# A change to a kernel

A Trainium2 kernel in raw Bass for eight cores. Each change is traced through the code before it is run; then its result is given, and at the end why.

## The inputs

From the reference program:

~~~python
D_MODEL = 1024
BATCH = 8
SEQ = 4096
DEPTH = 1
HEAD_DIM = 64
DIL_GROUPS = ((128, 1), (512, 4), (2048, 16))
DIL_HEADS = 4
DIL_WIDTH = len(DIL_GROUPS) * DIL_HEADS * HEAD_DIM
DIL_OUT = DIL_HEADS * HEAD_DIM
SWA_Q_HEADS = 16
SWA_KV_HEADS = 2
SWA_REP = SWA_Q_HEADS // SWA_KV_HEADS
SWA_WINDOW = 128
SWA_Q_WIDTH = SWA_Q_HEADS * HEAD_DIM
SWA_KV_WIDTH = SWA_KV_HEADS * HEAD_DIM
N_ALIBI_HEADS = SWA_Q_HEADS + len(DIL_GROUPS) * DIL_HEADS
ATTN_BLOCK = 128
SPLIT_SIZES = (DIL_WIDTH, DIL_WIDTH, DIL_WIDTH, SWA_Q_WIDTH, SWA_KV_WIDTH, SWA_KV_WIDTH, D_MODEL, D_MODEL)
SPLIT_POINTS = tuple(sum(SPLIT_SIZES[:i + 1]) for i in range(len(SPLIT_SIZES) - 1))
IN_COLS = sum(SPLIT_SIZES)
N_EXPERTS = 32
TOP_K = 4
D_FF = 1024
SWIGLU_LIMIT = 7.0
SWIGLU_ALPHA = 1.702
MOE_BLOCK = 128
LN_EPS = 1e-5
DEEPNORM_ALPHA = (2 * DEPTH) ** 0.25
DEEPNORM_BETA = (8 * DEPTH) ** -0.25
NEG_INF = -1e30
def setup_inputs(seed: int = 0) -> dict:
    key = jax.random.key(seed)
    ks = jax.random.split(key, 20)
    f32 = jnp.float32
    beta = DEEPNORM_BETA
    col_scale = jnp.concatenate([
        jnp.ones((2 * DIL_WIDTH,), f32), jnp.full((DIL_WIDTH,), beta, f32),
        jnp.ones((SWA_Q_WIDTH + SWA_KV_WIDTH,), f32), jnp.full((SWA_KV_WIDTH,), beta, f32),
        jnp.ones((2 * D_MODEL,), f32)])
    nrm = lambda k, shape: jax.random.normal(k, shape, f32)
    return {
        "x": nrm(ks[0], (BATCH, SEQ, D_MODEL)),
        "w_in": nrm(ks[1], (DEPTH, D_MODEL, IN_COLS)) * (D_MODEL ** -0.5) * col_scale,
        "sinks": 0.5 * nrm(ks[2], (DEPTH, SWA_Q_HEADS)),
        "w_proj_a": nrm(ks[3], (DEPTH, DIL_OUT, D_MODEL)) * (DIL_OUT ** -0.5),
        "w_proj_b": nrm(ks[4], (DEPTH, SWA_Q_WIDTH, D_MODEL)) * (SWA_Q_WIDTH ** -0.5),
        "w_out": nrm(ks[5], (DEPTH, D_MODEL, D_MODEL)) * (D_MODEL ** -0.5) * beta,
        "ln1_g": 1.0 + 0.05 * nrm(ks[6], (DEPTH, D_MODEL)),
        "ln1_b": 0.02 * nrm(ks[7], (DEPTH, D_MODEL)),
        "router_w": nrm(ks[8], (DEPTH, D_MODEL, N_EXPERTS)) * (D_MODEL ** -0.5),
        "router_b": 0.01 * nrm(ks[9], (DEPTH, N_EXPERTS)),
        "w_gate": nrm(ks[10], (DEPTH, N_EXPERTS, D_MODEL, D_FF)) * (D_MODEL ** -0.5),
        "b_gate": 0.02 * nrm(ks[11], (DEPTH, N_EXPERTS, D_FF)),
        "w_up": nrm(ks[12], (DEPTH, N_EXPERTS, D_MODEL, D_FF)) * (D_MODEL ** -0.5),
        "b_up": 0.02 * nrm(ks[13], (DEPTH, N_EXPERTS, D_FF)),
        "w_down": nrm(ks[14], (DEPTH, N_EXPERTS, D_FF, D_MODEL)) * (D_FF ** -0.5) * beta,
        "b_down": 0.02 * nrm(ks[15], (DEPTH, N_EXPERTS, D_MODEL)),
        "ln2_g": 1.0 + 0.05 * nrm(ks[16], (DEPTH, D_MODEL)),
        "ln2_b": 0.02 * nrm(ks[17], (DEPTH, D_MODEL)),
    }
~~~

## The kernel

This version passes the check below. Parts that the changes do not touch are left out, as marked.

~~~python
import numpy as np
from contextlib import ExitStack
import concourse.bass as bass
import concourse.mybir as mybir
from concourse.bass_utils import run_bass_kernel_spmd
F32 = mybir.dt.float32
BF16 = mybir.dt.bfloat16
I32 = mybir.dt.int32
U32 = mybir.dt.uint32
AF = mybir.ActivationFunctionType
ALU = mybir.AluOpType
AX = mybir.AxisListType
S = 4096
D = 1024
NT = S // 128
NCORES = 8
ALPHA = 2.0 ** 0.25
LN_EPS = 1e-5
NEG = -1.0e30
NE = 32
CAP = 640
NB = CAP // 128
SG = CAP // 2
NSLOT = NE * CAP
IN_COLS = 5632
C_AQ, C_AK, C_AV, C_BQ, C_BK, C_BV, C_GA, C_GB = 0, 768, 1536, 2304, 3328, 3456, 3584, 4608
SLOPES = [2.0 ** (-8.0 * (h + 1) / 28.0) for h in range(28)]
MASKS = [(127, 1), (128, 1), (128, 4), (128, 16)]
DIL = [1, 1, 4, 16]
def host_consts():
    ident = np.eye(128, dtype=np.float32)
    nd = np.zeros((128, 4, 256), dtype=np.float32)
    k = np.arange(128)[:, None]
    q = np.arange(256)[None, :]
    for m, (maxd, scale) in enumerate(MASKS):
        diff = q - k
        nd[:, m, :] = np.where((diff >= 0) & (diff <= maxd), -8.0 * scale * diff, NEG)
    return ident, nd.reshape(128, 4 * 256)
JOBS = []
for _i in range(6):
    JOBS += [(0, _i), (1 + _i % 3, _i // 3)]
JOBS += [(0, 6), (0, 7)]
NJ = len(JOBS)
# ... lines 44 to 68 stand in the diff
    nd = sum(16 for j in range(u // 16) if JOBS[j][0] > 0) + (u % 16 + 1 if JOBS[u // 16][0] > 0 else 0)
    return nd, u + 1 - nd
class Own:
    def __init__(self, sem):
        self.sem, self.n = sem, 0
    def mark(self, inst):
        inst.then_inc(self.sem, 1)
        self.n += 1
def build():
    nc = bass.Bass("TRN2", target_bir_lowering=False)
    x = nc.dram_tensor("x", [S, D], F32, kind="ExternalInput").ap()
    w_in = nc.dram_tensor("w_in", [D, IN_COLS], F32, kind="ExternalInput").ap()
    ident_d = nc.dram_tensor("ident", [128, 128], F32, kind="ExternalInput").ap()
    negd_d = nc.dram_tensor("negd", [128, 1024], F32, kind="ExternalInput").ap()
    sinkc_d = nc.dram_tensor("sinkc", [128, 16], F32, kind="ExternalInput").ap()
    out = nc.dram_tensor("out", [S, D], F32, kind="ExternalOutput").ap()
    o_d = nc.dram_tensor("o_scratch", [S, 1280], BF16, kind="ExternalOutput").ap()
    nd_d = nc.dram_tensor("nd_scratch", [S, 780], F32, kind="ExternalOutput").ap()
    w_in_v = w_in.rearrange("(dc p) c -> p dc c", p=128)
    wpa_d = nc.dram_tensor("w_proj_a", [256, D], F32, kind="ExternalInput").ap()
    wpb_d = nc.dram_tensor("w_proj_b", [D, D], F32, kind="ExternalInput").ap()
    wo_d = nc.dram_tensor("w_out", [D, D], F32, kind="ExternalInput").ap()
    lnp_d = nc.dram_tensor("lnp", [128, 4 * D], F32, kind="ExternalInput").ap()
    rw_d = nc.dram_tensor("router_w", [D, 32], F32, kind="ExternalInput").ap()
    rb_d = nc.dram_tensor("rb", [128, 32], F32, kind="ExternalInput").ap()
    cst_d = nc.dram_tensor("cst", [128, 320], F32, kind="ExternalInput").ap()
    wgate_d = nc.dram_tensor("w_gate", [32, D, D], F32, kind="ExternalInput").ap()
    wup_d = nc.dram_tensor("w_up", [32, D, D], F32, kind="ExternalInput").ap()
    wdown_d = nc.dram_tensor("w_down", [32, D, D], F32, kind="ExternalInput").ap()
    bgu_d = nc.dram_tensor("bgu", [128, 512], F32, kind="ExternalInput").ap()
    bdn_d = nc.dram_tensor("b_down", [32, D], F32, kind="ExternalInput").ap()
    y32_d = nc.dram_tensor("y32_scratch", [S, D], F32, kind="ExternalOutput").ap()
    xs_d = nc.dram_tensor("xs_scratch", [NSLOT, D], BF16, kind="ExternalOutput").ap()
    ys_d = nc.dram_tensor("ys_scratch", [NSLOT + 128, D], BF16, kind="ExternalOutput").ap()
    gs_d = nc.dram_tensor("gs_scratch", [NSLOT, 1], F32, kind="ExternalOutput").ap()
    gT_d = nc.dram_tensor("gT_scratch", [32, S], F32, kind="ExternalOutput").ap()
    es = ExitStack()
    with es:
        def sb(name, shape, dt, st=es):
            return st.enter_context(nc.sbuf_tensor("sb_" + name, shape, dt))
        def ps(name, shape, dt, st=es):
            return st.enter_context(nc.psum_tensor("ps_" + name, shape, dt))
        def sem(name):
            return es.enter_context(nc.semaphore(name))
        s_bar = sem("barrier")
        def barrier(e, k):
            e.drain().then_inc(s_bar, 1)
            e.wait_ge(s_bar, 5 * k)
        ident = sb("ident", [128, 128], F32)
        identb = sb("identb", [128, 128], BF16)
        esink = sb("esink", [128, 8, 2], F32)
        idx_all = sb("idx_all", [128, NT * 4], I32)
        gate_all = sb("gate_all", [128, NT * 4], F32)
        cst = sb("cst", [128, 320], F32)
        utri, ones_f, iota_e, ebase = cst[:, 0:128], cst[:, 128:256], cst[:, 256:288], cst[:, 288:320]
        W0 = sb("W0", [128, 8192], BF16)
        OT0 = sb("OT0", [128, 5120], BF16)
        XM = sb("XM", [128, 36864], BF16)
        xm = XM[:].rearrange("p (c t) -> p c t", c=8)
        xT, mT = xm[:, :, 512:S + 512], xm[:, :, 0:S]
        v_own = Own(sem("v_own"))
        a_own = Own(sem("a_own"))
        p_own = Own(sem("p_own"))
        NU = 16 * NJ
        with ExitStack() as p1:
            negd = sb("negd", [128, 4, 256], F32, p1)
            QT = [sb("QT%d" % i, [128, S + 128], BF16, p1) for i in range(2)]
            KT = [sb("KT0", [128, S], BF16, p1), OT0]
            V = [sb("V%d" % i, [128, NT, 2, 65], BF16, p1) for i in range(2)]
            wq = [sb("wq%d" % i, [128, 8, 128], BF16, p1) for i in range(2)]
            wk = [sb("wk%d" % i, [128, 8, 128], BF16, p1) for i in range(2)]
            wv = [sb("wv%d" % i, [128, 8, 128], BF16, p1) for i in range(2)]
            bias = [sb("bias%d" % i, [128, 2, 512], F32, p1) for i in range(2)]
            tmp = [sb("tmp%d" % i, [128, 2, 512], F32, p1) for i in range(2)]
            PT = [sb("PT%d" % i, [128, 2, 512], BF16, p1) for i in range(4)]
            ob = [sb("ob%d" % i, [128, 4, 2, 64], BF16, p1) for i in range(2)]
            raw = [sb("raw%d" % i, [128, 2, 2, 65], F32, p1) for i in range(3)]
            den = [sb("den%d" % i, [128, 2, 2], F32, p1) for i in range(2)]
# ... lines 147 to 160 stand in the diff
        d_ob = [sem("d_ob%d" % i) for i in range(2)]
        d_raw = [sem("d_raw%d" % i) for i in range(3)]
        d_nd = [sem("d_nd%d" % i) for i in range(2)]
        d_oc = [sem("d_oc%d" % i) for i in range(2)]
        s1_set, s1_esink, s1_bias = sem("s1_set"), sem("s1_esink"), sem("s1_bias")
        s0_tr, s0_ea, s0_ev = sem("s0_tr"), sem("s0_ea"), sem("s0_ev")
        s1_pj, s1_pja, s1_pjv = sem("s1_pj"), sem("s1_pja"), sem("s1_pjv")
        s1_sc, s1_add, s1_exp, s1_pv = sem("s1_sc"), sem("s1_add"), sem("s1_exp"), sem("s1_pv")
        s1_oa, s1_ov = sem("s1_oa"), sem("s1_ov")
        def width(g):
            return 384 if g == 3 else 512
        def sp_1(e):
            e.dma_start(out=ident[:], in_=ident_d).then_inc(d_ident, 16)
            e.dma_start(out=negd[:].rearrange("p m c -> p (m c)"), in_=negd_d).then_inc(d_negd, 16)
            e.dma_start(out=esink[:].rearrange("p a h -> p (a h)"), in_=sinkc_d).then_inc(d_sink, 16)
            for u in range(NU):
                j, t = u // 16, u % 16
                g, p = JOBS[j]
                nd, ns = outs(u)
                if g == 0 and t % 2 == 1:
                    i = ns // 2 - 1
                    e.wait_ge(s1_ov, ns)
                    e.dma_start(out=o_d[(t - 1) * 256:(t + 1) * 256, p * 128:(p + 1) * 128].rearrange("(n q) c -> q n c", q=128),
                                in_=ob[i % 2][:].rearrange("q n h c -> q n (h c)")).then_inc(d_ob[i % 2], 16)
                    if j == NJ - 1 and t == 7:
                        e.wait_ge(d_ob[0], 16 * 29)
                        e.wait_ge(d_oc[0], 16 * 5)
                        e.wait_ge(s1_sc, 16 * 12)
                        attn_in(e, 0)
                elif g > 0:
                    i = nd - 1
                    r = DIL[g]
                    nbs = NT // r
                    t0 = 2 * t // nbs + r * 128 * (2 * t % nbs)
                    rows = nd_d[t0:t0 + 255 * r + 1:r, (p * 3 + g - 1) * 130:(p * 3 + g) * 130]
                    e.wait_ge(s1_oa, nd)
                    e.dma_start(out=rows.rearrange("(n q) c -> q n c", q=128),
                                in_=raw[i % 3][:].rearrange("q n h c -> q n (h c)")).then_inc(d_raw[i % 3], 16)
            for i in range(2):
                e.wait_ge(d_ob[i], 16 * 32)
            for i in range(3):
# ... lines 202 to 214 stand in the diff
                        e.dma_start(out=wq[j % 2][:, :, h * 64:(h + 1) * 64], in_=w_in_v[:, :, c0:c0 + 64]).then_inc(d_wq[j % 2], 16)
                else:
# ... lines 217 to 225 stand in the diff
                g, p = JOBS[j]
                if j >= 2:
                    e.wait_ge(s1_add, 16 * (j - 1))
                for h in range(2):
                    for kb in range(2):
                        m = e.tensor_scalar(out=bias[j % 2][:, h, kb * 256:(kb + 1) * 256], in0=negd[:, g, :],
                                            scalar1=float(slopes_of(g, p)[h]), scalar2=None, op0=ALU.mult)
                m.then_inc(s1_bias, 1)
            def sums_in(i):
                pp, t = i // 8, i % 8
                if i == 0:
                    e.wait_ge(s0_tr, NT)
                if i % 8 == 0:
                    for k in range(3):
                        e.wait_ge(d_raw[k], 16 * 16 * (pp + 1))
                if i >= 2:
                    e.wait_ge(p_own.sem, combined[i - 2])
                e.dma_start(out=nd[i % 2][:].rearrange("q n g h c -> q n (g h c)"),
                            in_=nd_d[t * 512:(t + 1) * 512, pp * 390:(pp + 1) * 390].rearrange("(n q) c -> q n c", q=128)).then_inc(d_nd[i % 2], 16)
            def combine(i):
                pp, t = i // 8, i % 8
                b = nd[i % 2]
                e.wait_ge(d_nd[i % 2], 16 * (i // 2 + 1))
                p_own.mark(e.tensor_tensor(out=b[:, :, 0, :, :], in0=b[:, :, 0, :, :], in1=b[:, :, 1, :, :], op=ALU.add))
                e.wait_ge(p_own.sem, p_own.n)
                p_own.mark(e.tensor_tensor(out=b[:, :, 0, :, :], in0=b[:, :, 0, :, :], in1=b[:, :, 2, :, :], op=ALU.add))
                e.wait_ge(p_own.sem, p_own.n)
                if i >= 2:
                    e.wait_ge(d_oc[i % 2], 16 * (i // 2))
                p_own.mark(e.tensor_tensor(out=b[:, :, 0, :, 64], in0=b[:, :, 0, :, 64], in1=minus[:], op=ALU.pow))
                e.wait_ge(p_own.sem, p_own.n)
                p_own.mark(e.tensor_tensor(out=oc[i % 2][:], in0=b[:, :, 0, :, 0:64],
                                           in1=b[:, :, 0, :, 64:65].to_broadcast([128, 4, 2, 64]), op=ALU.mult))
                combined.append(p_own.n)
                e.wait_ge(p_own.sem, p_own.n)
                e.dma_start(out=o_d[t * 512:(t + 1) * 512, 1024 + pp * 128:1152 + pp * 128].rearrange("(n q) c -> q n c", q=128),
                            in_=oc[i % 2][:].rearrange("q n h c -> q n (h c)")).then_inc(d_oc[i % 2], 16)
            combined = []
            p_own.mark(e.memset(minus[:], -1.0))
            x_in(0)
            e.dma_start(out=wk[1][:], in_=w_in_v[:, :, C_BK:C_BK + 128]).then_inc(d_wk[1], 16)
            e.dma_start(out=wv[1][:], in_=w_in_v[:, :, C_BV:C_BV + 128]).then_inc(d_wv[1], 16)
            weights_in(0)
            x_in(1)
            for i in range(2):
                e.memset(V[i][:, :, :, 64:65], 1.0)
                m = e.memset(QT[i][:, S:S + 128], 0.0)
            m.then_inc(s1_set, 1)
# ... lines 274 to 282 stand in the diff
                for i in {8: (0, 1), 9: (2, 3), 10: (4, 5), 11: (6, 7)}.get(j, ()):
                    sums_in(i)
                    if i >= 1:
                        combine(i - 1)
                if j == 11:
                    combine(7)
            sums_in(8)
            for i in range(8, 16):
                if i + 1 < 16:
                    sums_in(i + 1)
                if i == 14:
                    first_weights(e)
                combine(i)
            for i in range(2):
# ... lines 297 to 309 stand in the diff
                kind, j, tg = GROUPS[n]
                if n >= 2:
                    if by_act(n - 2):
                        e.wait_ge(s1_pja, TAKEN[n - 2][0])
                    else:
                        e.wait_ge(s1_pjv, TAKEN[n - 2][1])
                d = 1 if j < 0 else j // 2 % 2
                nth = 1 if j < 0 else 1 + (j // 2) // 2 + (d == 1)
                if tg == 0:
                    if kind == "Q":
                        e.wait_ge(d_wq[j % 2], 16 * sum(2 if JOBS[x][0] == 0 else 1 for x in range(j % 2, j + 1, 2)))
                    elif kind in "kK":
                        e.wait_ge(d_wk[d], 16 * nth)
                    else:
                        e.wait_ge(d_wv[d], 16 * nth)
                if kind in "kQK":
                    w = wq[j % 2] if kind == "Q" else wk[d]
                    for dc in range(8):
                        m = e.matmul(out=pj[n % 2][:], lhsT=w[:, dc, :], rhs=xT[:, dc, tg * 512:(tg + 1) * 512],
                                     start=(dc == 0), stop=(dc == 7))
                else:
                    r = 1 if j < 0 else DIL[JOBS[j][0]]
                    nbs = NT // r
                    for k4 in range(4):
                        qb = tg * 4 + k4
                        t0 = qb // nbs + r * 128 * (qb % nbs)
                        for dc in range(8):
                            m = e.matmul(out=pj[n % 2][:, k4 * 128:(k4 + 1) * 128],
                                         lhsT=xT[:, dc, t0:t0 + 127 * r + 1:r], rhs=wv[d][:, dc, :],
                                         start=(dc == 0), stop=(dc == 7))
                m.then_inc(s1_pj, 1)
            def scores(u):
                j, t = u // 16, u % 16
                g = JOBS[j][0]
                Kb, Qb = KT[int(g > 0)], QT[j % 2]
                for kb in range(2):
                    kblk = 2 * t + kb
# ... lines 347 to 353 stand in the diff
                j, t = u // 16, u % 16
                g = JOBS[j][0]
                nbs = NT // DIL[g]
                Vb = V[int(g > 0)]
                e.wait_ge(s1_exp, u + 1)
                if u >= 2:
                    nd, ns = outs(u - 2)
                    if JOBS[(u - 2) // 16][0] > 0:
                        e.wait_ge(s1_oa, nd)
                    else:
                        e.wait_ge(s1_ov, ns)
                for q in range(2):
                    qb = 2 * t + q
                    for h in range(2):
                        if qb % nbs > 0:
                            P = PT[u % 4] if q == 1 else PT[(u - 1) % 4]
                            c0 = (1 - q) * 256 + 128
                            e.matmul(out=pO[u % 2][:, q, h, :], lhsT=P[:, h, c0:c0 + 128], rhs=Vb[:, qb - 1, h, :],
                                     start=True, stop=False)
# ... lines 373 to 400 stand in the diff
            kind, j, tg = GROUPS[n]
            r = 1 if j < 0 else DIL[JOBS[j][0]]
            d = int(j >= 0 and JOBS[j][0] > 0)
            if kind in "vV":
                return (V[d][:, tg * 4:(tg + 1) * 4, :, 0:64],
                        pj[n % 2][:].rearrange("p (k h c) -> p k h c", k=4, h=2))
            dst = QT[j % 2] if kind == "Q" else KT[d]
            if r == 1:
                return dst[:, tg * 512:(tg + 1) * 512], pj[n % 2][:]
            w = 512 // r
            return (dst[:, 0:S].rearrange("p (r m) -> p r m", r=r)[:, :, tg * w:(tg + 1) * w],
                    pj[n % 2][:].rearrange("p (m r) -> p r m", r=r))
        def act_1(e):
            def take(n):
                e.wait_ge(s1_pj, n + 1)
                dst, src = place_of(n)
                e.copy(out=dst, in_=src).then_inc(s1_pja, 1)
            def turned(tg):
# ... lines 419 to 425 stand in the diff
                if nd > 3:
                    e.wait_ge(d_raw[(nd - 1) % 3], 16 * ((nd - 1) // 3))
# ... lines 428 to 441 stand in the diff
                    if u >= 4:
                        e.wait_ge(s1_pv, u - 2)
                    e.activation(out=PT[u % 4][:, :, 0:w], in_=tmp[u % 2][:, :, 0:w], func=AF.Exp, scale=0.125).then_inc(s1_exp, 1)
                    for n in groups_at(u):
                        if by_act(n):
# ... lines 447 to 452 stand in the diff
                dst, src = place_of(n)
                e.tensor_copy(out=dst, in_=src).then_inc(s1_pjv, 1)
            def turned(tg):
# ... lines 456 to 462 stand in the diff
                i = (ns - 1) // 2
                b = u % 2
                e.wait_ge(s1_pv, u + 1)
                v_own.mark(e.tensor_tensor(out=den[b][:], in0=pO[b][:, :, :, 64],
                                           in1=esink[:, p, :].unsqueeze(1).to_broadcast([128, 2, 2]), op=ALU.add))
                e.wait_ge(v_own.sem, v_own.n)
                v_own.mark(e.reciprocal(out=den[b][:], in_=den[b][:]))
                e.wait_ge(v_own.sem, v_own.n)
                if i >= 2 and t % 2 == 0:
                    e.wait_ge(d_ob[i % 2], 16 * (i // 2))
                e.tensor_tensor(out=ob[i % 2][:, t % 2 * 2:t % 2 * 2 + 2, :, :], in0=pO[b][:, :, :, 0:64],
# ... lines 474 to 488 stand in the diff
                    if u % 16 == 0:
                        e.wait_ge(s1_bias, j + 1)
# ... lines 491 to 503 stand in the diff
        def quarter(q, kind):
            n = 3 * q + kind
            w, m = (0, n) if n < 3 else (1 + (n - 3) // 4, (n - 3) % 4)
            return W[w][:, m * 2048:(m + 1) * 2048].rearrange("p (c f) -> p c f", c=8)
        wga, wgb, wpb = [[quarter(q, kind) for q in range(4)] for kind in range(3)]
        wpa = W0[:, 6144:8192].rearrange("p (c f) -> p c f", c=2)
        wo = W[4][:].rearrange("p (c f) -> p c f", c=8)
        oT = [OT0[:].rearrange("p (c t) -> p c t", c=10), W[3][:, 2048:7168].rearrange("p (c t) -> p c t", c=10)]
        NYB = 3
        with ExitStack() as p2:
            rw = sb("rw", [128, 8, 32], F32, p2)
            rb = sb("rb", [128, 32], F32, p2)
            ln1 = sb("ln1", [128, 2, 1024], F32, p2)
            sa = sb("sa", [128, 512], F32, p2)
            sb_ = sb("sb", [128, 512], F32, p2)
            xz = [sb("xz%d" % i, [128, D], F32, p2) for i in range(4)]
            ybf = [W[3][:, 7168:8192]] + [sb("ybf%d" % i, [128, D], BF16, p2)[:] for i in range(1, NYB)]
            yT = sb("yT", [128, 8, 128], F32, p2)
            stats = sb("stats", [128, 12], F32, p2)
            mv = [sb("mv%d" % i, [128, 4], F32, p2) for i in range(2)]
            nhalf = sb("nhalf", [128, 1], F32, p2)
            lg = sb("lg", [128, 32], F32, p2)
            top8 = sb("top8", [128, 8], F32, p2)
            idx8 = sb("idx8", [128, 8], U32, p2)
            idxf = [sb("idxf%d" % i, [128, 4], F32, p2) for i in range(2)]
            mask = sb("mask", [128, 32], F32, p2)
            slotf = sb("slotf", [128, 32], F32, p2)
            ovf = sb("ovf", [128, 32], F32, p2)
            lim = sb("lim", [128, 32], F32, p2)
            CNT = sb("CNT", [128, 32], F32, p2)
            oh = sb("oh", [128, 4, 4, 32], F32, p2)
            j4 = sb("j4", [128, 4, 32], F32, p2)
            gd = sb("gd", [128, 4, 32], F32, p2)
            gts = oh[0:32, :, :, :].rearrange("p t k x -> p (t k x)")
            slotk = sb("slotk", [128, 4, 4], F32, p2)
            okk = sb("okk", [128, 4, 4], F32, p2)
            e16 = sb("e16", [128, 4, 4], F32, p2)
            s4 = sb("s4", [128, 4], F32, p2)
            GA, GB, PA, PB, Z0, Z1, TB, CL = [ps("B%d" % i, [128, 512], F32, p2) for i in range(8)]
        d_c2, d_wpa, d_wo2 = sem("d_c2"), sem("d_wpa"), sem("d_wo2")
        d_w2 = [sem("d_w2_%d" % i) for i in range(4)]
        d_oT = [sem("d_oT%d" % i) for i in range(2)]
        d_x2 = [sem("d_x2_%d" % i) for i in range(4)]
        d_y32 = [sem("d_y32_%d" % i) for i in range(4)]
        d_xs2 = [sem("d_xs2_%d" % i) for i in range(NYB)]
        d_gs2, d_gts = sem("d_gs2"), sem("d_gts")
        s2_ga, s2_gb, s2_pa, s2_pb, s2_o, s2_rt, s2_lg, s2_ps, s2_gt = (sem("s2_" + n) for n in (
            "ga", "gb", "pa", "pb", "o", "rt", "lg", "ps", "gt"))
        s2_sa, s2_sb, s2_yTe, s2_yb, s2_e, s2_gts = (sem("s2_" + n) for n in ("sa", "sb", "yTe", "yb", "e", "gts"))
        s2_ma, s2_mb, s2_z, s2_var, s2_y, s2_mask, s2_dif, s2_clr, s2_idx, s2_gate, s2_gd = (sem("s2_" + n) for n in (
            "ma", "mb", "z", "var", "y", "mask", "dif", "clr", "idx", "gate", "gd"))
        s2_add, s2_rs = sem("s2_add"), sem("s2_rs")
        Y_AT, LOGITS_AT, CAST_AT, POS_AT, PLACE_AT = 10, 12, 12, 13, 14
        EXP_AT, GATE_AT, GT_AT = 19, 20, 21
        NSLOTS = NSL + 15
        SENT = 2 * (NSL - GT_AT + 1)
        def tile_at(s, first):
            t = s - first
            return t // 2 if t >= 0 and t % 2 == 0 and t // 2 < NT else None
        def group_at(s, first):
            k = s - first
            return k // 8 if k >= 0 and k % 8 == 0 and k // 8 < 8 else None
        def quarter_in(e, q):
            e.dma_start(out=wga[q], in_=w_in_v[:, :, C_GA + q * 256:C_GA + (q + 1) * 256]).then_inc(d_w2[q], 16)
            e.dma_start(out=wgb[q], in_=w_in_v[:, :, C_GB + q * 256:C_GB + (q + 1) * 256]).then_inc(d_w2[q], 16)
            for h in range(2):
                e.dma_start(out=wpb[q][h * 64:(h + 1) * 64, :, :],
                            in_=wpb_d[h * 512:(h + 1) * 512, q * 256:(q + 1) * 256].rearrange("(c p) d -> p c d", p=64)).then_inc(d_w2[q], 16)
        def first_weights(e):
            e.dma_start(out=wpa, in_=wpa_d.rearrange("(c p) d -> p c d", p=128)).then_inc(d_wpa, 16)
            quarter_in(e, 0)
        def pool_2w(e):
            for q in range(1, 4):
                quarter_in(e, q)
            for hf in range(2):
                hs = slice(hf * 512, (hf + 1) * 512)
                e.dma_start(out=wo[:, :, hs], in_=wo_d.rearrange("(c p) d -> p c d", p=128)[:, :, hs]).then_inc(d_wo2, 16)
        def sp_2w(e):
            e.dma_start(out=cst[:], in_=cst_d).then_inc(d_c2, 16)
            e.dma_start(out=rw[:], in_=rw_d.rearrange("(dc p) e -> p dc e", p=128)).then_inc(d_c2, 16)
# ... lines 584 to 615 left out
        def pe_2(e):
            def front(s):
# ... lines 618 to 622 left out
                for bank, done, free, w_ in ((GA, s2_ga, s2_sa, wga[q]), (GB, s2_gb, s2_sb, wgb[q])):
                    if s >= 1:
                        e.wait_ge(free, s)
                    for dc in range(8):
                        m = e.matmul(out=bank[:], lhsT=w_[:, dc, qs], rhs=xT[:, dc, ts],
# ... lines 628 to 700 left out
        def act_2(e):
            for s in range(NSLOTS):
                k = group_at(s, GT_AT)
                if k is not None:
# ... lines 705 to 707 left out
                    e.copy(out=gts, in_=TB[0:32, :]).then_inc(s2_gts, 1)
# ... lines 709 to 715 left out
                if 0 <= t < 2 * NT:
# ... lines 717 to 720 left out
                    e.copy(out=yT[:, hf * 4:(hf + 1) * 4, :], in_=TB[:].rearrange("p (c t) -> p c t", c=4)).then_inc(s2_yTe, 1)
                T = tile_at(s, CAST_AT)
                if T is not None:
                    if T >= NYB:
                        e.wait_ge(d_xs2[T % NYB], 64 * (T // NYB))
                    e.copy(out=ybf[T % NYB], in_=xz[T % 4][:]).then_inc(s2_yb, 1)
# ... lines 727 to 730 left out
        def dve_2(e):
# ... lines 732 to 777 left out
            def residual(t):
                T, hf = t // 2, t % 2
                hs = slice(hf * 512, (hf + 1) * 512)
# ... lines 781 to 783 left out
                e.scalar_tensor_tensor(out=xz[T % 4][:, hs], in0=xz[T % 4][:, hs], scalar=float(ALPHA), in1=(Z0, Z1)[hf][:],
# ... lines 785 to 832 left out
        def pool_2(e):
# ... lines 834 to 839 left out
            for s in range(NSLOTS):
# ... lines 841 to 857 left out
                elif s > GT_AT:
# ... lines 859 to 861 left out
                if s in (NSL - 6, NSL - 4, NSL - 2, NSL):
# ... lines 863 to 865 left out
                    elif s == NSL - 4:
                        load(e, 0, wup, wup_d, d_wu, 0)
                    elif s == NSL - 2:
# ... lines 869 to 878 left out
        with ExitStack() as p4:
# ... lines 880 to 887 left out
            pT = [ps("pT%d" % i, [128, 1024], BF16, p4) for i in range(2)]
            pG = [ps("pG%d" % i, [128, 512], F32, p4) for i in range(2)]
            pU = [ps("pU%d" % i, [128, 512], F32, p4) for i in range(2)]
            pY = [ps("pY%d" % i, [128, 512], F32, p4) for i in range(2)]
# ... lines 892 to 952 left out
        def pe_3(e):
            def turn(e_, blk):
                n = e_ * NTB + blk
                if blk == 0:
                    e.wait_ge(d_xs[e_ % 2], 16 * (e_ // 2 + 1))
                if n >= 2:
                    e.wait_ge(s3_Te, n - 1)
                for dc in range(8):
                    m = e.transpose(out=pT[n % 2][:, dc * 128:(dc + 1) * 128],
                                    in_=xs[e_ % 2][:, blk, dc * 128:(dc + 1) * 128], identity=identb[:])
                m.then_inc(s3_T, 1)
            for blk in range(NTB):
                turn(0, blk)
            for e_ in range(NE):
# ... lines 967 to 970 left out
                for n in range(16):
# ... lines 972 to 987 left out
                    if n in TURN_AT and e_ + 1 < NE:
                        turn(e_ + 1, TURN_AT.index(n))
# ... lines 990 to 1000 left out
        def act_3(e):
            def turned(e_, blk):
                n = e_ * NTB + blk
                e.wait_ge(s3_T, n + 1)
                if e_ >= 2 and blk == 0:
                    e.wait_ge(s3_U, (e_ - 1) * 16)
                e.copy(out=xsT[e_ % 2][:, :, blk * 128:(blk + 1) * 128],
                       in_=pT[n % 2][:].rearrange("p (c t) -> p c t", c=8)).then_inc(s3_Te, 1)
            for blk in range(NTB):
                turned(0, blk)
            for e_ in range(NE):
                for n in range(16):
# ... lines 1013 to 1017 left out
                    if n in TURN_AT and e_ + 1 < NE:
                        turned(e_ + 1, TURN_AT.index(n))
# ... lines 1020 to 1074 left out
        with ExitStack() as p5:
# ... lines 1076 to 1082 left out
            pZ = [ps("pZ%d" % i, [128, 1024], F32, p5) for i in range(2)]
# ... lines 1084 to 1245 left out
~~~

## The check

Each version is built for the chip and then run in the instruction-level simulator with its race detector on. The run must end, and the outputs must be finite and agree with the reference within bounds. A version can fail by a data race, a semaphore race, a deadlock, NaN or inf, wrong values, a read of memory that it has not written, or a refusal by the build. The simulator fills memory that was never written with NaN and refuses most reads of bytes that still belong to an earlier tile.

## Change 1, to the kernel above

~~~diff
--- before.py
+++ after.py
@@ -44,25 +44,38 @@
 def slopes_of(g, p):
     return (SLOPES[p], SLOPES[8 + p]) if g == 0 else tuple(SLOPES[16 + (g - 1) * 4 + 2 * p + h] for h in range(2))
 GROUPS = []
-for _t in range(8):
-    GROUPS += [("k", -1, _t), ("v", -1, _t), ("Q", 0, _t)]
-FIRST = {0: 0}
-for _j in range(1, NJ):
+for _t in range(9):
+    if _t < 8:
+        GROUPS += [("k", -1, _t), ("v", -1, _t), ("Q", 0, _t)]
+    if _t > 0:
+        GROUPS += [("Q", 1, _t - 1), ("K", 1, _t - 1), ("V", 1, _t - 1)]
+FIRST = {}
+for _j in range(2, NJ):
     FIRST[_j] = len(GROUPS)
     GROUPS += [("Q", _j, _t) for _t in range(8)]
     if JOBS[_j][0] > 0:
         GROUPS += [("K", _j, _t) for _t in range(8)] + [("V", _j, _t) for _t in range(8)]
 FIRST[NJ] = len(GROUPS)
+PAST = {}
+for _n, (_kind, _j, _t) in enumerate(GROUPS):
+    PAST[_kind, _j] = _n + 1
 def by_act(n):
-    return n % 2 == 0 if n < 24 else JOBS[GROUPS[n][1]][0] > 0
+    kind, j, t = GROUPS[n]
+    return n % 2 == 0 if j < 1 else JOBS[j][0] > 0
 TAKEN = []
 for _n in range(len(GROUPS)):
     _a, _v = TAKEN[-1] if TAKEN else (0, 0)
     TAKEN.append((_a + by_act(_n), _v + (not by_act(_n))))
+def early(tg):
+    n0 = 0 if tg == 0 else 6 * tg - 3
+    return range(n0, n0 + 3)
 def groups_at(u):
     j, t = u // 16, u % 16
     if j + 1 >= NJ:
         return range(0)
+    if j == 0:
+        n0 = early(t // 2 + 1)[-1] + 1 if t < 14 else early(7)[-1] + 4
+        return range(n0, n0 + 1) if t % 2 == 0 else range(n0 + 1, n0 + 3)
     n0, n1 = FIRST[j + 1], FIRST[j + 2]
     return range(n0 + (n1 - n0) * t // 16, n0 + (n1 - n0) * (t + 1) // 16)
 def outs(u):
@@ -147,14 +160,18 @@
             minus = sb("minus", [128, 4, 2], F32, p1)
             with ExitStack() as p0:
                 xb = [sb("xb%d" % i, [128, 4, D], BF16, p0) for i in range(2)]
-                pst = [ps("pst%d" % i, [128, 1024], BF16, p0) for i in range(4)]
             nd = [sb("nd%d" % i, [128, 4, 3, 2, 65], F32, p1) for i in range(2)]
             oc = [sb("oc%d" % i, [128, 4, 2, 64], BF16, p1) for i in range(2)]
             pS = [ps("pS%d" % i, [128, 2, 512], F32, p1) for i in range(2)]
             pj = [ps("pj%d" % i, [128, 512], F32, p1) for i in range(2)]
             pO = [ps("pO%d" % i, [128, 2, 2, 65], F32, p1) for i in range(2)]
+        pst = [pS[1][:, k, :].bitcast(BF16) for k in range(2)]
+        NEARLY = 14
+        def scores_of(u):
+            return pS[0] if u < NEARLY else pS[u % 2]
         d_ident, d_negd, d_sink = sem("d_ident"), sem("d_negd"), sem("d_sink")
         d_xb = [sem("d_xb%d" % i) for i in range(2)]
+        d_x0 = [sem("d_x0_%d" % i) for i in range(4)]
         d_wq = [sem("d_wq%d" % i) for i in range(2)]
         d_wk = [sem("d_wk%d" % i) for i in range(2)]
         d_wv = [sem("d_wv%d" % i) for i in range(2)]
@@ -202,13 +219,17 @@
                 e.wait_ge(d_raw[i], 16 * 32)
         def pool_1(e):
             def x_in(tg):
+                if tg == 0:
+                    for k in range(4):
+                        e.dma_start(out=xb[0][:, k, :], in_=x[k * 128:(k + 1) * 128, :]).then_inc(d_x0[k], 16)
+                    return
                 if tg >= 2:
                     e.wait_ge(s0_tr, 4 * (tg - 1))
                 e.dma_start(out=xb[tg % 2][:], in_=x[tg * 512:(tg + 1) * 512, :].rearrange("(n p) d -> p n d", p=128)).then_inc(d_xb[tg % 2], 16)
             def weights_in(j):
                 g, p = JOBS[j]
                 if j >= 2:
-                    e.wait_ge(s1_pj, FIRST[j - 2] + 8 if j >= 3 else 24)
+                    e.wait_ge(s1_pj, PAST["Q", j - 2])
                 if g == 0:
                     for h in range(2):
                         c0 = C_BQ + (8 * h + p) * 64
@@ -217,9 +238,9 @@
                     c0, d = (g - 1) * 256 + p * 128, j // 2 % 2
                     e.dma_start(out=wq[j % 2][:], in_=w_in_v[:, :, C_AQ + c0:C_AQ + c0 + 128]).then_inc(d_wq[j % 2], 16)
                     if j == 3:
-                        e.wait_ge(s1_pj, 24)
+                        e.wait_ge(s1_pj, PAST["v", -1])
                     elif j >= 5:
-                        e.wait_ge(s1_pj, FIRST[j - 4] + 24)
+                        e.wait_ge(s1_pj, PAST["V", j - 4])
                     e.dma_start(out=wk[d][:], in_=w_in_v[:, :, C_AK + c0:C_AK + c0 + 128]).then_inc(d_wk[d], 16)
                     e.dma_start(out=wv[d][:], in_=w_in_v[:, :, C_AV + c0:C_AV + c0 + 128]).then_inc(d_wv[d], 16)
             def bias_of(j):
@@ -274,9 +295,9 @@
             weights_in(1)
             e.wait_ge(d_negd, 16)
             bias_of(0)
-            bias_of(1)
             for tg in range(2, 8):
                 x_in(tg)
+            bias_of(1)
             for j in range(2, NJ):
                 weights_in(j)
                 bias_of(j)
@@ -297,13 +318,16 @@
                 e.wait_ge(d_oc[i], 16 * 8)
         def pe_1(e):
             def turn(tg):
-                e.wait_ge(d_xb[tg % 2], 16 * (tg // 2 + 1))
                 for k in range(4):
                     i = tg * 4 + k
-                    if i >= 4:
-                        e.wait_ge(s0_ea if i % 2 == 0 else s0_ev, (i - 4) // 2 + 1)
+                    if tg == 0:
+                        e.wait_ge(d_x0[k], 16)
+                    elif k == 0:
+                        e.wait_ge(d_xb[tg % 2], 16 * (tg // 2 + (tg % 2)))
+                    if i >= 2:
+                        e.wait_ge(s0_ea if i % 2 == 0 else s0_ev, i // 2)
                     for c in range(8):
-                        m = e.transpose(out=pst[k][:, c * 128:(c + 1) * 128], in_=xb[tg % 2][:, k, c * 128:(c + 1) * 128],
+                        m = e.transpose(out=pst[k % 2][:, c * 128:(c + 1) * 128], in_=xb[tg % 2][:, k, c * 128:(c + 1) * 128],
                                         identity=identb[:])
                     m.then_inc(s0_tr, 1)
             def group(n):
@@ -347,7 +371,7 @@
                     n = 128 if g == 3 and kb == 1 else 256
                     for h in range(2):
                         hs = slice(h * 64, h * 64 + 64)
-                        m = e.matmul(out=pS[u % 2][:, h, kb * 256:kb * 256 + n], lhsT=Kb[hs, kblk * 128:(kblk + 1) * 128],
+                        m = e.matmul(out=scores_of(u)[:, h, kb * 256:kb * 256 + n], lhsT=Kb[hs, kblk * 128:(kblk + 1) * 128],
                                      rhs=Qb[hs, kblk * 128:kblk * 128 + n], start=True, stop=True)
                 m.then_inc(s1_sc, 1)
             def values(u):
@@ -373,28 +397,40 @@
                         m = e.matmul(out=pO[u % 2][:, q, h, :], lhsT=PT[u % 4][:, h, q * 256:q * 256 + 128], rhs=Vb[:, qb, h, :],
                                      start=(qb % nbs == 0), stop=True)
                 m.then_inc(s1_pv, 1)
-            e.wait_ge(s1_set, 2)
-            turn(0)
-            for tg in range(8):
-                if tg + 1 < 8:
-                    turn(tg + 1)
-                e.wait_ge(s0_ea, 2 * tg + 2)
-                e.wait_ge(s0_ev, 2 * tg + 2)
-                for n in range(3 * tg, 3 * tg + 3):
-                    group(n)
-            for u in range(NU):
+            def unit(u):
                 j = u // 16
-                if u % 16 == 0:
-                    na, nv = TAKEN[FIRST[j + 1] - 1 if j > 0 else 23]
+                if u % 16 == 0 and j > 0:
+                    na, nv = TAKEN[FIRST[j + 1] - 1]
                     e.wait_ge(s1_pja, na)
                     e.wait_ge(s1_pjv, nv)
-                if u >= 2:
+                elif u < NEARLY and u % 2 == 0:
+                    na, nv = TAKEN[early(u // 2 + 1)[-1]]
+                    e.wait_ge(s1_pja, na)
+                    e.wait_ge(s1_pjv, nv)
+                if 1 <= u <= NEARLY:
+                    e.wait_ge(s1_add, u)
+                elif u == NEARLY + 1:
+                    e.wait_ge(s0_ea, 16)
+                    e.wait_ge(s0_ev, 16)
+                elif u >= 2:
                     e.wait_ge(s1_add, u - 1)
                 scores(u)
                 for n in groups_at(u):
                     group(n)
                 if u >= 2:
                     values(u - 2)
+            e.wait_ge(s1_set, 2)
+            for tg in range(8):
+                turn(tg)
+                e.wait_ge(s0_ea, 2 * tg + 2)
+                e.wait_ge(s0_ev, 2 * tg + 2)
+                for n in early(tg):
+                    group(n)
+                if tg >= 1:
+                    unit(2 * tg - 2)
+                    unit(2 * tg - 1)
+            for u in range(NEARLY, NU):
+                unit(u)
             values(NU - 2)
             values(NU - 1)
         def place_of(n):
@@ -419,7 +455,7 @@
                 for k in (0, 2):
                     i = tg * 4 + k
                     e.wait_ge(s0_tr, i + 1)
-                    e.copy(out=xT[:, :, i * 128:(i + 1) * 128], in_=pst[k][:].rearrange("p (c t) -> p c t", c=8)).then_inc(s0_ea, 1)
+                    e.copy(out=xT[:, :, i * 128:(i + 1) * 128], in_=pst[k % 2].rearrange("p (c t) -> p c t", c=8)).then_inc(s0_ea, 1)
             def result(u):
                 nd = outs(u)[0]
                 e.wait_ge(s1_pv, u + 1)
@@ -428,14 +464,7 @@
                 e.copy(out=raw[(nd - 1) % 3][:], in_=pO[u % 2][:]).then_inc(s1_oa, 1)
             e.wait_ge(d_sink, 16)
             e.activation(out=esink[:], in_=esink[:], func=AF.Exp).then_inc(s1_esink, 1)
-            turned(0)
-            for tg in range(8):
-                if tg + 1 < 8:
-                    turned(tg + 1)
-                for n in range(3 * tg, 3 * tg + 3):
-                    if by_act(n):
-                        take(n)
-            for u in range(NU + 2):
+            def unit(u):
                 if u < NU:
                     w = width(JOBS[u // 16][0])
                     e.wait_ge(s1_add, u + 1)
@@ -447,6 +476,16 @@
                             take(n)
                 if u >= 2 and JOBS[(u - 2) // 16][0] > 0:
                     result(u - 2)
+            for tg in range(8):
+                turned(tg)
+                for n in early(tg):
+                    if by_act(n):
+                        take(n)
+                if tg >= 1:
+                    unit(2 * tg - 2)
+                    unit(2 * tg - 1)
+            for u in range(NEARLY, NU + 2):
+                unit(u)
         def dve_1(e):
             def take(n):
                 e.wait_ge(s1_pj, n + 1)
@@ -456,7 +495,7 @@
                 for k in (1, 3):
                     i = tg * 4 + k
                     e.wait_ge(s0_tr, i + 1)
-                    e.tensor_copy(out=xT[:, :, i * 128:(i + 1) * 128], in_=pst[k][:].rearrange("p (c t) -> p c t", c=8)).then_inc(s0_ev, 1)
+                    e.tensor_copy(out=xT[:, :, i * 128:(i + 1) * 128], in_=pst[k % 2].rearrange("p (c t) -> p c t", c=8)).then_inc(s0_ev, 1)
             def result(u):
                 p, t = JOBS[u // 16][1], u % 16
                 ns = outs(u)[1]
@@ -474,15 +513,7 @@
                                 in1=den[b][:].unsqueeze(3).to_broadcast([128, 2, 2, 64]), op=ALU.mult).then_inc(s1_ov, 1)
             e.wait_ge(d_ident, 16)
             e.tensor_copy(out=identb[:], in_=ident[:]).then_inc(s1_set, 1)
-            turned(0)
-            for tg in range(8):
-                if tg + 1 < 8:
-                    turned(tg + 1)
-                for n in range(3 * tg, 3 * tg + 3):
-                    if not by_act(n):
-                        take(n)
-            e.wait_ge(s1_esink, 1)
-            for u in range(NU + 2):
+            def unit(u):
                 if u < NU:
                     j = u // 16
                     w = width(JOBS[j][0])
@@ -491,13 +522,24 @@
                     e.wait_ge(s1_sc, u + 1)
                     if u >= 2:
                         e.wait_ge(s1_exp, u - 1)
-                    e.tensor_tensor(out=tmp[u % 2][:, :, 0:w], in0=pS[u % 2][:, :, 0:w], in1=bias[j % 2][:, :, 0:w],
+                    e.tensor_tensor(out=tmp[u % 2][:, :, 0:w], in0=scores_of(u)[:, :, 0:w], in1=bias[j % 2][:, :, 0:w],
                                     op=ALU.add).then_inc(s1_add, 1)
                     for n in groups_at(u):
                         if not by_act(n):
                             take(n)
                 if u >= 2 and JOBS[(u - 2) // 16][0] == 0:
                     result(u - 2)
+            e.wait_ge(s1_esink, 1)
+            for tg in range(8):
+                turned(tg)
+                for n in early(tg):
+                    if not by_act(n):
+                        take(n)
+                if tg >= 1:
+                    unit(2 * tg - 2)
+                    unit(2 * tg - 1)
+            for u in range(NEARLY, NU + 2):
+                unit(u)
         NSL = 8 * NT // 4
         pW = ExitStack()
         W = [W0] + [sb("W%d" % i, [128, 8192], BF16, pW) for i in range(1, 5)]
~~~

### Trace

1. Hunks in order.
 - Tables: `GROUPS` interleaves job 1's Q, K, V with job 0's; new `PAST` and `early`; `by_act`, `FIRST` and `groups_at` follow.
 - Buffers: the four `pst` banks go; `pst` becomes two bf16 views of `pS[1]`; `scores_of` and `d_x0` are new.
 - Pool: `x_in(0)` becomes four DMAs; weight waits use `PAST`; `bias_of(1)` moves after `x_in(2..7)`.
 - PE: `turn` uses two banks; `unit(u)` is interleaved with `turn` and `early`.
 - ACT and DVE: the same interleaving; `pst[k % 2]`; `s1_esink` is waited earlier.

2. Group numbers. t=0 gives 0,1,2; t=1 gives 3,4,5 and then Q1,K1,V1 of tile 0 as 6,7,8; t=7 gives 39..41 and 42..44; t=8 gives 45..47. `early(0)`=0..2, `early(1)`=3..5, `early(7)`=39..41. `groups_at(0)`: `early(1)[-1]+1`=6; u=1: 7,8; u=12: 42; u=13: 43,44; u=14: 41+4=45; u=15: 46,47. All 48 are issued once, in ascending order, so `s1_pj` values match n. ACT and DVE walk the same sequence, so `TAKEN` counts agree with their increments. `FIRST[2]`=48 and unit 16 starts there.

3. Are the weights and x ready for the moved groups? Group 6 has tg 0 and waits `d_wq[1]` at 16 and group 7 `d_wk[0]` at 16 (j=1 gives d=0, nth=1); job -1 uses d=1. Both loads precede `x_in(2)` on Pool. JOBS[1] has dilation 1, so Q1/K1/V1 of tile tg-1 read only x columns 512(tg-1)..512tg, which `s0_ea` and `s0_ev` at 2tg+2 already cover. With dilation 1 no stride reaches a later tile.

4. Does a later weight load overwrite one in use? `weights_in(2)` refills `wq[0]` after `PAST["Q",0]`=42, the count after group 41. j=3 refills `wq[1]` after `PAST["Q",1]`=46, and `wk[1]`, `wv[1]` after `PAST["v",-1]`=41; k's last is 39. j=5 waits `PAST["V",1]`=48 for `wk[0]`. For j≥4, `PAST["Q", j-2]` equals the old `FIRST+8`. TensorE matmuls complete in program order, so each count covers the earlier reads.

5. x buffers. tg 0: each k waits its own `d_x0[k]` at 16. `d_xb[0]` then counts tg 2,4,6: waits 16*(1+0)=16, 32, 48. `d_xb[1]`: tg 1 gives 16*(0+1)=16, tg 3 gives 32, tg 7 gives 64. `x_in(2)` rewrites `xb[0]` after `s0_tr` 4, all of turn(0). `x_in(3)` waits 8, so no semaphore has two DMAs in flight. `nd` and `oc` lie over `xb`; `sums_in(0)` still waits `s0_tr` at NT.

6. Transpose banks. `pS[1][:, k, :]` is 512 fp32, one 2 KiB bank, viewed as 1024 bf16. Even i uses the first bank, read by ACT; odd i the second, read by DVE. i=2 waits `s0_ea` ≥1, covering i=0; i=3 waits `s0_ev` ≥1; i=4 waits `s0_ea` ≥2, covering i=2; i=31 waits `s0_ev` ≥15, covering i=29. PE never writes the bank being read. Transpose output stays bf16 for bf16 input, contiguous even runs, as the Trainium skill's PSUM page asks for 2-byte transposes. The operand is a dtype view of an aligned tile.

7. Does a score meet a transpose in `pS[1]`? `scores_of(u)` gives `pS[0]` for u<14 and u=14. u=15 is the first `pS[1]` use, behind `s0_ea` 16 and `s0_ev` 16, which are the totals of 2 per tile times 8. All transposes are earlier on PE. The score matmuls have `start=True`, so leftover bits do not accumulate, and with g=0 the whole 512 columns are written before DVE reads them.

8. Is single-buffered `pS[0]` guarded? For u=1..14 PE waits `s1_add` ≥u, meaning unit u-1 was read. u=15 uses the other tile. u=16 waits 15, which covers unit 14. u=17 waits 16, covering unit 15. The two halves h still write separate banks from their two row tiles.

9. Operands of the scores. u=0 and 1 read Q columns up to 639 and K up to 511; u=0 waits `TAKEN[5]`, so Q of tile 1 is in place. u=12 waits `TAKEN[41]`, all of job 0. u=14 has no TAKEN wait, but u=12's covers Q to 4095, and the pad columns 4096..4223 come from the memset counted in `s1_set`. `values(u)` reads V of blocks no later than its unit, covered by the same waits. u=16 waits `TAKEN[47]`.

10. Can the interleaving deadlock? PE unit u: scores, `groups_at(u)`, `values(u-2)`. Scores(u) needs DVE's add of u-1. In DVE unit u-1 the add needs `s1_sc` u and `s1_exp` u-2, both from earlier units; it comes before `result(u-3)`, which needs `values(u-3)` from PE unit u-1, already issued. ACT's exp of u needs `s1_pv` ≥u-2, from PE unit u-1. turn(tg) needs ACT and DVE to have reached `turned(tg)`, after unit 2tg-3, whose last needs are PE's unit 2tg-3. The order is consistent.

11. Pool in that order: `weights_in(0)`, `weights_in(1)` and `bias_of(0)` precede `x_in(2)` and wait on no compute. `x_in(7)` waits `s0_tr` 24, turn(5), which needs units up to 7, and those need only x tiles through 5 and bias 0. `bias_of(1)` follows and DVE wants it only at unit 16. Increments of `s1_bias` stay in order. `s1_esink` depends only on ACT's first instruction, so DVE's early wait resolves.

12. Other reuse. `tmp[u % 2]` waits `s1_exp` u-1; PT slots and `pO` keep their waits. K1 goes to `OT0`, V1 to `V[1]`, Q1 to `QT[1]`: first uses, and job 0 reads none of them. `pj[n % 2]` waits by the new `by_act(n-2)`, which agrees with who takes each group. Four semaphores are added; no SBUF grows and PSUM loses a nested block.

13. Weighing. No fault was met. The riskiest new access is the score at u=15 into `pS[1]` after the transposes; `e.wait_ge(s0_ea, 16)` and `e.wait_ge(s0_ev, 16)` close it. What remains is the builder's treatment of the bitcast view. The forecast is that the version passes.

Verdict before the run: it passes the check (chance of passing: 86 in 100).

### Result

The version passed the check. It also gave the right result on a Trainium2 chip.

## Why change 1 passed

A near version failed with a semaphore race:

~~~text
SemaphoreRace: PE (I-47) waits for semaphore $107 d_xb0 >= 16, which can be met by Pool (I-36899) (incremented it to 16) and also by Pool (I-36902) (incremented it to 64): on hardware the wait may pass after either.
~~~

From that version to this one:

~~~diff
--- before.py
+++ after.py
@@ -172,4 +172,5 @@
         d_ident, d_negd, d_sink = sem("d_ident"), sem("d_negd"), sem("d_sink")
         d_xb = [sem("d_xb%d" % i) for i in range(2)]
+        d_x0 = [sem("d_x0_%d" % i) for i in range(4)]
         d_wq = [sem("d_wq%d" % i) for i in range(2)]
         d_wk = [sem("d_wk%d" % i) for i in range(2)]
@@ -221,5 +222,5 @@
                 if tg == 0:
                     for k in range(4):
-                        e.dma_start(out=xb[0][:, k, :], in_=x[k * 128:(k + 1) * 128, :]).then_inc(d_xb[0], 16)
+                        e.dma_start(out=xb[0][:, k, :], in_=x[k * 128:(k + 1) * 128, :]).then_inc(d_x0[k], 16)
                     return
                 if tg >= 2:
@@ -321,7 +322,7 @@
                     i = tg * 4 + k
                     if tg == 0:
-                        e.wait_ge(d_xb[0], 16 * (k + 1))
+                        e.wait_ge(d_x0[k], 16)
                     elif k == 0:
-                        e.wait_ge(d_xb[tg % 2], 16 * (tg // 2 + 1) + (48 if tg % 2 == 0 else 0))
+                        e.wait_ge(d_xb[tg % 2], 16 * (tg // 2 + (tg % 2)))
                     if i >= 2:
                         e.wait_ge(s0_ea if i % 2 == 0 else s0_ev, i // 2)
~~~

The place most likely to break is the first load of x. The change splits `x_in(0)` into four DMAs, so that the first transpose can start after 128 rows. In `turn(0)` PE must know which of the four slices has landed.

The near version put all four on `d_xb[0]` and waited `16 * (k + 1)`. Its message names this: PE (I-47) waits for `d_xb0 >= 16`, and that can be met by Pool (I-36899), which brings the count to 16, and by I-36902, which brings it to 64. Nothing orders the four. The DMA page of the Trainium skill gives the rule: each engine adds its own part on finishing, so with two DMAs in flight on one semaphore a count below the sum does not say which has landed. It asks for one semaphore per in-flight slot. On a chip the near version could transpose a slice not yet loaded (not run).

Here each slice has its own: `.then_inc(d_x0[k], 16)` and `e.wait_ge(d_x0[k], 16)`. `d_xb[0]` then counts tiles 2, 4 and 6 only, and the wait `16 * (tg // 2 + (tg % 2))` gives 16, 32, 48. Tile 2 is issued behind `s0_tr` 4 and tile 4 behind `s0_tr` 12, so one x load at a time uses `d_xb[0]`.

The reused `pS[1]` is kept by `s0_ea` and `s0_ev` at 16 before unit 15.

The trace in hindsight. The forecast was right. Step 5 decided it: each slice waits its own `d_x0[k]`, and 16, 32, 48 and 16, 32, 64 recount correctly. Its words "no semaphore has two DMAs in flight" are true of the x semaphores but not of every semaphore: `weights_in(0)` issues two DMAs on `d_wq[0]`, and that is safe because the wait asks for the full sum, 32. In step 11, "those need only x tiles through 5" is one too many for the units: units 6 and 7 run at tg 4 and need tiles through 4; tile 5 is for turn(5) itself. Step 13 named the score in `pS[1]` as riskiest, while the near failure lay in the x load. The result settles the open doubt about the bitcast view: the build took it.

To carry over. When one load is split into several DMAs so that a consumer can start on the first piece, check that each piece has its own semaphore, that the wait asks for the full sum, or that each increment the wait does not count is ordered after the wait or after the increments it counts, and recount later waits on the old semaphore.
